# Rework of the norm critical paths: halved last squares with a new `sq_ready` count, earlier pool-norm sums in their own bank, finer `pool_res`, and reordered modulation sums and splits around the norms

A Trainium2 kernel in raw Bass, reviewed for correctness before it was run.

## The reference

~~~python
import jax, jax.numpy as jnp
from jax import lax
import numpy as np
D_MODEL = 2048
BATCH = 1
SEQ = 256
DEPTH = 2
HEAD_DIM = 128
N_HEADS = D_MODEL // HEAD_DIM
N_SB_HEADS = N_HEADS // 2
N_FOX_HEADS = N_HEADS - N_SB_HEADS
Q_BLOCK = 128
POOL_WINDOWS = (2, 4, 8, 16)
N_POOL_GROUPS = len(POOL_WINDOWS)
POOL_GROUP = D_MODEL // N_POOL_GROUPS
D_FF = ((int(8 * D_MODEL / 3) + 255) // 256) * 256
CONV_WIDTH = 3
N_MOD = 6
EPS = 1e-6
N_ATTN_LAYERS = (DEPTH + 1) // 2
N_POOL_LAYERS = DEPTH // 2
kernel_name = "stickbreak_fox_pool_convffn_adaln"
def rms_norm(x, gain):
    xf = x.astype(jnp.float32)
    y = xf * lax.rsqrt(jnp.mean(xf * xf, axis=-1, keepdims=True) + EPS)
    return (y * gain.astype(jnp.float32)).astype(x.dtype)
def modulate(h, shift, scale):
    return h * (1.0 + scale[:, None, :]) + shift[:, None, :]
def attention_mixer(h, w_in, b_forget, w_out):
    B, S, D = h.shape
    proj = h @ w_in
    qkv = proj[..., :3 * D].reshape(B, S, 3, N_HEADS, HEAD_DIM)
    q = qkv[:, :, 0].transpose(0, 2, 1, 3)
    k = qkv[:, :, 1].transpose(0, 2, 1, 3)
    v = qkv[:, :, 2].transpose(0, 2, 1, 3)
    f_logit = proj[..., 3 * D:].astype(jnp.float32) + b_forget.astype(jnp.float32)
    F = jnp.cumsum(jax.nn.log_sigmoid(f_logit), axis=1).transpose(0, 2, 1)
    nb = S // Q_BLOCK
    q_blocks = q.reshape(B, N_HEADS, nb, Q_BLOCK, HEAD_DIM).transpose(2, 0, 1, 3, 4)
    F_blocks = F.reshape(B, N_FOX_HEADS, nb, Q_BLOCK).transpose(2, 0, 1, 3)
    starts = jnp.arange(nb, dtype=jnp.int32) * Q_BLOCK
    s_idx = jnp.arange(S)
    v_sb, v_fx = v[:, :N_SB_HEADS], v[:, N_SB_HEADS:]
    scale = HEAD_DIM ** -0.5
    def block(args):
        qb, Fq, start = args
        t_idx = start + jnp.arange(Q_BLOCK)
        z = jnp.einsum('bhqd,bhkd->bhqk', qb, k).astype(jnp.float32) * scale
        z_sb, z_fx = z[:, :N_SB_HEADS], z[:, N_SB_HEADS:]
        strict = s_idx[None, :] < t_idx[:, None]
        log_rest = jnp.where(strict, jax.nn.log_sigmoid(-z_sb), 0.0)
        log_after = lax.cumsum(log_rest, axis=3, reverse=True) - log_rest
        w_sb = jnp.where(strict, jnp.exp(jax.nn.log_sigmoid(z_sb) + log_after), 0.0)
        o_sb = jnp.einsum('bhqk,bhkd->bhqd', w_sb.astype(v.dtype), v_sb)
        causal = s_idx[None, :] <= t_idx[:, None]
        logits = z_fx + Fq[..., :, None] - F[:, :, None, :]
        p = jax.nn.softmax(jnp.where(causal, logits, -jnp.inf), axis=-1)
        o_fx = jnp.einsum('bhqk,bhkd->bhqd', p.astype(v.dtype), v_fx)
        return jnp.concatenate([o_sb, o_fx], axis=1)
    out = lax.map(block, (q_blocks, F_blocks, starts))
    out = out.transpose(1, 0, 3, 2, 4).reshape(B, S, D)
    return out @ w_out
def pool_mixer(h, w_pool, pool_scale):
    B, S, D = h.shape
    hf = h.astype(jnp.float32).reshape(B, S, N_POOL_GROUPS, POOL_GROUP)
    cs = jnp.cumsum(hf, axis=1)
    pos = jnp.arange(S)
    diffs = []
    for g, w in enumerate(POOL_WINDOWS):
        c_g = cs[:, :, g]
        lagged = jnp.pad(c_g, ((0, 0), (w, 0), (0, 0)))[:, :S]
        count = jnp.minimum(pos + 1, w).astype(jnp.float32)[None, :, None]
        diffs.append((c_g - lagged) / count - hf[:, :, g])
    d = jnp.stack(diffs, axis=2).astype(h.dtype)
    y = jnp.einsum('bsgc,gce->bsge', d, w_pool).reshape(B, S, D)
    return y * pool_scale
def conv_ffn(h, w_up, conv_w, conv_b, w_down):
    S = h.shape[1]
    u = h @ w_up
    up = jnp.pad(u, ((0, 0), (CONV_WIDTH - 1, 0), (0, 0)))
    y = conv_b
    for i in range(CONV_WIDTH):
        y = y + up[:, i:i + S] * conv_w[i]
    a, g = jnp.split(y, 2, axis=-1)
    return (jax.nn.silu(g) * a) @ w_down
def setup_inputs(seed: int = 0) -> dict:
    key = jax.random.key(seed)
    ks = jax.random.split(key, 16)
    n = jax.random.normal
    D, F2 = D_MODEL, 2 * D_FF
    return {
        "x": n(ks[0], (BATCH, SEQ, D), jnp.float32),
        "c": n(ks[1], (BATCH, D), jnp.float32),
        "w_mod": n(ks[2], (DEPTH, D, N_MOD * D), jnp.float32) * (0.5 * D ** -0.5),
        "b_mod": n(ks[3], (DEPTH, N_MOD * D), jnp.float32) * 0.02,
        "norm_gain": 1.0 + 0.1 * n(ks[4], (DEPTH, 2, D), jnp.float32),
        "w_attn_in": n(ks[5], (N_ATTN_LAYERS, D, 3 * D + N_FOX_HEADS), jnp.float32) * D ** -0.5,
        "b_forget": jax.random.uniform(ks[6], (N_ATTN_LAYERS, N_FOX_HEADS), jnp.float32, 1.0, 4.0),
        "w_attn_out": n(ks[7], (N_ATTN_LAYERS, D, D), jnp.float32) * D ** -0.5,
        "w_pool": n(ks[8], (N_POOL_LAYERS, N_POOL_GROUPS, POOL_GROUP, POOL_GROUP), jnp.float32) * POOL_GROUP ** -0.5,
        "pool_scale": 1.0 + 0.1 * n(ks[9], (N_POOL_LAYERS, D), jnp.float32),
        "w_up": n(ks[10], (DEPTH, D, F2), jnp.float32) * D ** -0.5,
        "conv_w": n(ks[11], (DEPTH, CONV_WIDTH, F2), jnp.float32) * CONV_WIDTH ** -0.5,
        "conv_b": n(ks[12], (DEPTH, F2), jnp.float32) * 0.02,
        "w_down": n(ks[13], (DEPTH, D_FF, D), jnp.float32) * D_FF ** -0.5,
        "final_gain": 1.0 + 0.1 * n(ks[14], (D,), jnp.float32),
    }
def reference(x, c, w_mod, b_mod, norm_gain, w_attn_in, b_forget, w_attn_out, w_pool, pool_scale,
              w_up, conv_w, conv_b, w_down, final_gain):
    cond = jax.nn.silu(c)
    for l in range(DEPTH):
        mod = cond @ w_mod[l] + b_mod[l]
        sh1, sc1, g1, sh2, sc2, g2 = jnp.split(mod, N_MOD, axis=-1)
        h = modulate(rms_norm(x, norm_gain[l, 0]), sh1, sc1)
        i = l // 2
        if l % 2 == 0:
            y = attention_mixer(h, w_attn_in[i], b_forget[i], w_attn_out[i])
        else:
            y = pool_mixer(h, w_pool[i], pool_scale[i])
        x = x + g1[:, None, :] * y
        h = modulate(rms_norm(x, norm_gain[l, 1]), sh2, sc2)
        x = x + g2[:, None, :] * conv_ffn(h, w_up[l], conv_w[l], conv_b[l], w_down[l])
    return rms_norm(x, final_gain)
_drawn_inputs = setup_inputs
def setup_inputs(seed=0):
    import zlib
    import numpy as np
    out = dict(_drawn_inputs(seed))
    spreads = {}
    factors = {'conv_b': 7.199}
    for name, (base, spread) in spreads.items():
        noise = np.random.default_rng([zlib.crc32(name.encode()), seed]).standard_normal(out[name].shape)
        drawn = base * np.exp(spread * noise) if base else spread * noise
        out[name] = __import__('jax').numpy.asarray(drawn.astype(out[name].dtype))
    for name, factor in factors.items():
        out[name] = (out[name] * factor).astype(out[name].dtype)
    return out
~~~

## The kernel before

This version passed the check below.

Parts that the change does not touch are left out, as marked.

~~~python
from contextlib import ExitStack
import concourse.bass as bass
from concourse import mybir
ALU = mybir.AluOpType
ACT = mybir.ActivationFunctionType
F32 = mybir.dt.float32
F32R = mybir.dt.float32r
AX_X = mybir.AxisListType.X
P = 128
NEG = -1.0e30
EPS = 1e-6
ds = bass.ds
def decoder_trunk(nc, x, c, w_mod, b_mod, norm_gain, w_attn_in, b_forget, w_attn_out, w_pool,
                  pool_scale, w_up, conv_w, conv_b, w_down, final_gain, out):
    _, SEQ, D = x.shape
    LAYERS = w_mod.shape[0]
    F2 = w_up.shape[2]
    FF = F2 // 2
    NF = b_forget.shape[1]
    HD = 128
    QT = SEQ // P
    KT = D // P
    FT = FF // P
    FT2 = 2 * FT
    assert SEQ == 256 and D == 2048 and LAYERS == 2 and NF == 8 and FT == 44
    SCALE = float(HD) ** -0.5
    NH = D // HD
    NSB = NH - NF
    UNIT_K, UNIT_N = 4, 512
    Q_QKV, Q_OUT, Q_UP, Q_DOWN = 12, 4, 2 * FT // 4, FT // 4
    QUAD_OUT = Q_QKV
    QUAD_FFN = [Q_QKV + Q_OUT, Q_QKV + Q_OUT + Q_UP + Q_DOWN + 1]
    QUAD_POOL = QUAD_FFN[1] - 1
    QUADS = QUAD_FFN[1] + Q_UP + Q_DOWN
    UNITS = 4 * QUADS
    BLOCKS = [(0, 4), (4, 4), (8, 3)]
    G_OUT = Q_QKV
    G_FFN = [G_OUT + 4, G_OUT + 4 + 2 * 11 + 12 + 4]
    G_POOL = G_FFN[1] - 4
    XG = [0, G_OUT, G_FFN[0] + 30, G_POOL, G_FFN[1] + 30]
    CHUNKS = w_mod.shape[2] // 512
    SH1, SC1, G1, SH2, SC2, G2 = [16 * n for n in range(6)]
    with ExitStack() as ctx:
        def sb(name, shape, dt=F32):
            return ctx.enter_context(nc.sbuf_tensor(name, shape, dt))
        def sem(name):
            return ctx.enter_context(nc.semaphore(name))
# ... lines 48 to 81 left out
        ps = ctx.enter_context(nc.psum_tensor("ps", [P, 8, 512], F32))
# ... lines 83 to 96 left out
        GAIN, PSC, FGAIN = 16, 80, 96
        def bank_tile(g2, t):
            return ps[:, 2 * g2 + t // 2, (t % 2) * 256:(t % 2) * 256 + 256]
        def pool_tile(gr, t):
            return bank_tile(2 + gr % 2, t)
        ROWS = [112, 96, 96] + [FT2] * 8
        def added(n, q):
            return n in (1, 2, 4) and q < 3
        ADDED = {k: i + 1 for i, k in enumerate((n, q) for n in (1, 2, 4) for q in range(3))}
        s_c = sem("c_landed")
        s_prm = sem("prm_landed")
        s_x = sem("x_landed")
        s_wf = sem("wf_landed")
        raw_landed = [sem(f"raw_landed{n}") for n in range(4)]
        mod_landed = [sem(f"mod_landed{n}") for n in range(4)]
        consts = sem("consts")
        c_t = sem("c_transposed")
        prm_t = sem("prm_transposed")
        prm_ready = sem("prm_ready")
        x_t = sem("x_transposed")
        x_copied = sem("x_copied")
# ... lines 118 to 167 left out
        SCHED = {}
# ... lines 169 to 179 left out
        ORDER = {"z": 0, "c": 1, "o": 2}
        for v in SCHED.values():
            v.sort(key=lambda s: (ORDER[s[0]], s[1]))
        ALLOC = {}
# ... lines 184 to 203 left out
        OUT_UNITS = [(0, 0), (0, 1), (0, 2), (1, 0), (1, 1), (1, 2), (0, 3), (1, 3)] + \
                    [(cg, ks) for cg in (2, 3) for ks in range(4)]
        def first_chunk(s):
            return 4 * (s % 2) + s // 2
        POS0 = 9
# ... lines 209 to 211 left out
        MOD_SUM = {}
# ... lines 213 to 221 left out
        MODS = {pos: 8 + sum(1 for p in range(pos) if mod_sum_at(p) is not None) for pos in range(64)}
        C_IDENT, C_ONES = 2, 3
        C_MASKS = C_ONES + 6 + 2 + 6
        C_POOL = C_MASKS + sum(1 + (2 << gr) - 1 + 4 + 2 for gr in range(4))
        block = ctx.enter_context(nc.Block())
        @block.sync
        def _(sp):
            def rows(v):
                return v.rearrange("(r p) -> r p", p=P)
            sp.dma_start(prow[0:KT, 0:P], rows(c[0])).then_inc(s_c, 16)
            sp.dma_start(prow[PSC:PSC + KT, 0:P], rows(pool_scale[0])).then_inc(s_prm, 16)
            sp.dma_start(prow[FGAIN:FGAIN + KT, 0:P], rows(final_gain)).then_inc(s_prm, 16)
            sp.dma_start(prow[GAIN:GAIN + 64, 0:P],
                         norm_gain.rearrange("l a (r p) -> (l a r) p", p=P)).then_inc(s_prm, 16)
            for l in range(LAYERS):
                sp.dma_start(prow[0:96, (1 + l) * P:(2 + l) * P], rows(b_mod[l])).then_inc(s_prm, 16)
                for i in range(3):
                    sp.dma_start(prow[0:FT2, CWcol(l, i):CWcol(l, i) + P], rows(conv_w[l, i])).then_inc(s_prm, 16)
                sp.dma_start(prow[0:FT2, CBcol(l):CBcol(l) + P], rows(conv_b[l])).then_inc(s_prm, 16)
            sp.dma_start(x_tok, x[0].rearrange("(a p) n -> p a n", p=P)).then_inc(s_x, 16)
            with nc.allow_non_contiguous_dma("the eight forget columns, the bias on every partition"):
                sp.dma_start(wf[:, :, :], w_attn_in[0, :, 3 * D:3 * D + NF]
                             .rearrange("(k p) n -> p k n", p=P)).then_inc(s_wf, 16)
                sp.dma_start(bfb[:, :], b_forget[0:1, :].to_broadcast([P, NF])).then_inc(s_wf, 16)
            sp.wait_ge(mod_acc, 14)
            def load(q, j, src):
                if not (isinstance(q, int) and q == 0):
                    sp.wait_ge(lo_ready, 8 * q + 2 * j - 6)
                sp.dma_start(raw[:, j % 4, :].rearrange("p (k n) -> p k n", k=UNIT_K),
                             src.rearrange("(k p) n -> p k n", p=P)).then_inc(raw_landed[j % 4], 16)
            for pos in range(48):
# ... lines 253 to 282 left out
            for b in range(8):
                k0, a = 4 * (b // 2), b % 2
                sp.wait_ge(y_cp[b % 2], b // 2 + 1)
                sp.dma_start(out[0, a * P:(a + 1) * P, k0 * P:(k0 + 4) * P],
                             o_tok[:, a, k0 * P:(k0 + 4) * P]).then_inc(s_out, 16)
            sp.wait_ge(s_out, 16 * 8)
        @block.gpsimd
        def _(pool):
# ... lines 291 to 298 left out
            def piece(l, c_all, c_l, j):
                if j < 4:
                    if not (isinstance(c_all, int) and c_all == 0):
                        pool.wait_ge(mod_acc, 14 * c_all + 2 * j - 6)
                elif j == 4:
                    pool.wait_ge(mod_first, 2 * c_all + 2)
                else:
                    pool.wait_ge(mod_acc, 14 * c_all + 2 * j - 8)
                pool.dma_start(mraw[:, j % 4, :, :],
                               w_mod[l, 256 * j:256 * j + 256, ds(512 * c_l, 512)]
# ... lines 309 to 354 left out
        def _(pe):
# ... lines 356 to 389 left out
            def group_slot_free(g):
                pe.wait_ge(bank0_free, g - 1)
                pe.wait_ge(bank1_free, g - 1)
            def mod_sum(c_all, a, o_written):
                pe.wait_ge(mod_added, c_all + 1)
                if not (isinstance(c_all, int) and c_all == 0):
# ... lines 396 to 398 left out
                for t in range(4):
                    i = mm(ps[:, 7, 256 + t:257 + t], macc[:, a, 0, t * P:(t + 1) * P], ones[:, 0:1],
                           start=True, stop=True)
                i.then_inc(mod_red, 1)
            def sum_squares(n, q):
                if added(n, q):
                    pe.wait_ge(sq_added, ADDED[(n, q)])
                else:
                    pe.wait_ge(sq_ready, 4 * n + q + 1)
                last = 1 if added(n, q) else 4
                for t in range(last):
                    i = mm(ps[:, 6, 0:SEQ], ones[:, :], sq[:, q % 2, t, :],
                           start=(q == 0 and t == 0), stop=(q == 3 and t == last - 1))
                i.then_inc(sum_done, 1)
            pe.wait_ge(consts, C_IDENT)
            pe.wait_ge(s_c, 16)
            nc.tensor.transpose(ps[:, 7, 0:KT], prow[0:KT, 0:P], ident[0:KT, 0:KT]).then_inc(c_t, 1)
            pe.wait_ge(s_prm, 16 * (3 + 5 * LAYERS))
            for b in range(11):
                i = nc.tensor.transpose(ps[:, 4 + b // 4, (b % 4) * P:(b % 4) * P + ROWS[b]],
                                        prow[0:ROWS[b], b * P:(b + 1) * P], ident[0:ROWS[b], 0:ROWS[b]])
                if b in (3, 7, 10):
                    i.then_inc(prm_t, 1)
            pe.wait_ge(s_x, 16)
            for b in range(8):
                if b >= 4:
                    pe.wait_ge(x_copied, b - 3)
                for t in range(2):
                    for a in range(QT):
                        k = 2 * b + t
                        i = nc.tensor.transpose(ps[:, b % 4, (2 * t + a) * P:(2 * t + a + 1) * P],
                                                x_tok[:, a, k * P:(k + 1) * P], ident[:, :])
                i.then_inc(x_t, 1)
            pe.wait_ge(prm_ready, 3)
            pe.wait_ge(consts, C_ONES)
            for q in range(4):
                sum_squares(0, q)
            def scores(n):
                pe.wait_ge(bank1_free, 3 * (n // 4) + (2 if n >= 4 else 3))
                if ALLOC[("z", n)] >= 3:
                    pe.wait_ge(att_free, ALLOC[("z", n)] - 2)
                z = att_bank(("z", n))
                k, q = kT[:, n % 4, :], qT[:, n % 4, :]
                if n < NSB:
                    mm(z[:, 0:256], k[:, 0:P], q, start=True, stop=False, skip_group_check=True)
                    i = mm(z[:, 256:384], k[:, P:2 * P], q[:, P:2 * P], start=False, stop=True, skip_group_check=True)
                else:
                    f = n - NSB
# ... lines 447 to 470 left out
            def head_out(n, mods_written):
# ... lines 472 to 480 left out
                pe.wait_ge(mod_ready, mods_written)
                pe.wait_ge(bank1_free, 3 * (n // 4) + 3)
                w = weights_buf(n)
                v0, v1 = (vv[:, a, (n % 4) * HD:(n % 4 + 1) * HD] for a in range(QT))
                mm(out_bank(n), v0, w[:, 0:256], start=True, stop=False)
                mm(out_bank(n)[:, P:256], v1, w[:, 256:384], start=False, stop=True).then_inc(o_done, 1)
            def forget_logits(cq):
                if cq == 0:
                    pe.wait_ge(wf_split, 1)
                    pe.wait_ge(ms_ready, 1)
                pe.wait_ge(hlo_ready, 4 * cq + 4)
                for a in range(QT):
# ... lines 493 to 500 left out
            def forget_sums():
                pe.wait_ge(f_dve, 2)
                mm(ps[:, 6, 0:NF], tri[:, :], nls[:, 0, :], start=True, stop=True)
                mm(ps[:, 6, NF:2 * NF], ones[:, :], nls[:, 0, :], start=True, stop=False)
                mm(ps[:, 6, NF:2 * NF], tri[:, :], nls[:, 1, :], start=False, stop=True).then_inc(f_done, 1)
            def attention_steps(pos):
                if pos == 13:
# ... lines 508 to 524 left out
                    group_slot_free(g)
                if kind == "v":
                    unit_tok(pos // 4, pos % 4, 4 * ks, ks == 0, ks == 3, qkv_slot(g))
                else:
                    unit(pos // 4, pos % 4, 4 * ks, ks == 0, ks == 3, h_hi, h_lo, qkv_slot(g),
                         h_need=0 if hg == 0 else None)
            pe.wait_ge(cond_s, 1)
            mod_sum(0, 1, 0)
            mod_sum(1, 0, 0)
            for pos in range(POS0):
                qkv_product(pos)
                if pos % 3 == 0:
                    forget_logits(pos // 3)
                else:
                    ch = 2 * (pos // 3) + 1 + pos % 3
                    mod_sum(ch, (ch + 1) % 2, 0)
            pe.wait_ge(consts, C_MASKS)
            for pos in range(POS0, 48):
# ... lines 543 to 546 left out
            for n, (cg, ks) in enumerate(OUT_UNITS):
                pos = 48 + n
                attention_steps(pos)
                if n == 9:
                    sum_squares(1, 0)
                if n == 10:
                    sum_squares(1, 1)
                if n == 14:
                    sum_squares(1, 2)
                if ks == 0:
                    group_slot_free(G_OUT + cg)
                pe.wait_ge(o_lo, 4 * (ks + 1))
                unit(QUAD_OUT + n // 4, n % 4, 4 * ks, ks == 0, ks == 3, g_hi, g_lo, cg % 2)
            mod_sum(8 + 15, 0, NH)
            sum_squares(1, 3)
            def mlp(l):
                q, g, nrm = QUAD_FFN[l], G_FFN[l], 2 * l + 1
                ch = 24 if l == 0 else 44
                gi = 11 * l
                for g0, n in BLOCKS:
                    last_block = n == 3
# ... lines 568 to 595 left out
                    else:
                        for cg in range(4):
                            group_slot_free(g + cg)
                            for ks in range(3):
# ... lines 600 to 605 left out
                                unit(q + u // 4, u % 4, 4 * ks, ks == 0, ks == 2, g_hi, g_lo, cg % 2)
                sum_squares(2 * l + 2, 3)
            mlp(0)
            def pool_project(gr):
                group_slot_free(G_POOL + gr)
                pe.wait_ge(hlo_ready, 2 * KT + 4 * gr + 4)
                unit_tok(QUAD_POOL, gr, 4 * gr, True, True, gr % 2)
            def pool_tokens(gr):
                pe.wait_ge(bank0_free, G_POOL + gr + 1)
                pe.wait_ge(bank1_free, G_POOL + gr + 1)
                if gr >= 2:
                    pe.wait_ge(pool_res, gr - 1)
                for t in range(4):
                    z0, z1 = (zs[:, gr % 2, a, t * P:(t + 1) * P] for a in range(QT))
                    o = pool_tile(gr, t)
                    mm(o[:, P:256], z1, pmat[:, gr, 256:384], start=t % 2 == 0, stop=False, skip_group_check=True)
                    i = mm(o, z0, pmat[:, gr, 0:256], start=False, stop=True, skip_group_check=True)
                i.then_inc(pool_y, 1)
            pe.wait_ge(consts, C_POOL)
            pe.wait_ge(mod_ready, 44)
            pool_project(0)
            pool_project(1)
            pool_tokens(0)
            pool_project(2)
            pool_tokens(1)
            pool_project(3)
            pool_tokens(2)
            pool_tokens(3)
            pe.wait_ge(pool_res, 4)
            for q in range(4):
                sum_squares(3, q)
            mlp(1)
            pe.wait_ge(bank1_free, G_FFN[1] + 34)
            for b in range(8):
                a, k0 = b % 2, 4 * (b // 2)
                pe.wait_ge(t_ready, 4 * KT + k0 + 4)
                if b >= 4:
                    pe.wait_ge(y_cp[b % 2], b // 2 - 1)
                for t in range(4):
                    i = nc.tensor.transpose(ps[:, b % 4, t * P:(t + 1) * P],
                                            xT[:, k0 + t, a * P:(a + 1) * P], ident[:, :])
                i.then_inc(y_t, 1)
        @block.scalar
        def _(act):
            def A(o, i, f, **kw):
                return nc.scalar.activation(o, i, f, **kw)
            def split(q, j):
                act.wait_ge(raw_landed[j % 4], 16 * (q + j // 4 + 1))
                for h in range(2):
# ... lines 655 to 659 left out
            def first_products(c_all, a, red):
                act.wait_ge(mod_landed[0], 32 * c_all + 16)
                if red is not None:
                    act.wait_ge(mod_red, red)
                for kk in range(2):
                    A(macc[:, a, kk, :], mraw[:, 0, kk, :], ACT.Copy,
                      scale=cond[:, kk:kk + 1]).then_inc(mod_first, 1)
            def squares(n, q):
                if n == 0:
                    act.wait_ge(x_copied, 2 * (q + 1))
                elif n == 3:
                    act.wait_ge(pool_res, q + 1)
                else:
                    act.wait_ge(bank1_free, XG[n] + q + 1)
                if 4 * n + q >= 2:
                    act.wait_ge(sum_done, 4 * n + q - 1)
                A(sq[:, q % 2, :, :], xT[:, 4 * q:4 * q + 4, :], ACT.Square).then_inc(sq_ready, 1)
            def root(n):
                act.wait_ge(ms_ready, n + 1)
                A(rstd[:, :], rstd[:, :], ACT.Sqrt).then_inc(rt_ready, 1)
            def modulate(n, tiles=range(KT)):
                l, m = n // 2, n % 2
                sh = 96 * l + (SH2 if m else SH1)
# ... lines 683 to 690 left out
            act.wait_ge(c_t, 1)
            A(cond[:, :], ps[:, 7, 0:KT], ACT.Silu).then_inc(cond_s, 1)
            act.wait_ge(cond_s, 1)
            first_products(0, 1, None)
            for b, (n0, n1) in enumerate(((0, 4), (4, 8), (8, 11))):
                act.wait_ge(prm_t, b + 1)
                for k in range(n0, n1):
                    i = A(prm[:, k * P:k * P + ROWS[k]], ps[:, 4 + b, (k - n0) * P:(k - n0) * P + ROWS[k]],
                          ACT.Copy)
                i.then_inc(prm_ready, 1)
            first_products(1, 0, None)
            for b in range(8):
# ... lines 703 to 740 left out
            def attention_steps(pos):
# ... lines 742 to 748 left out
                for kind, n in SCHED.get(pos, []):
                    if kind == "z":
                        (softplus_tail if n < NSB else softmax_exp)(n)
                    elif kind == "c" and n < NSB:
                        stick_weights(n)
                    elif kind == "o":
                        head_hi(n)
            for pos in range(POS0, 64):
                attention_steps(pos)
                for ch, j in mod_at(pos):
                    if j == 0:
                        first_products(ch, (ch + 1) % 2, ch - 1)
                split((pos + 2) // 4, (pos + 2) % 4)
                g = qkv_done(pos)
                if g is not None:
                    hg, kind, _ks = qkv_unit(pos)
                    dst = {"k": kT, "q": qT, "v": vv}[kind].rearrange("p a b -> p (a b)")
                    act.wait_ge(sub_used, 2 * pos + 2)
                    if hg:
                        if kind == "v":
                            act.wait_ge(o_done, 4 * hg)
                        else:
                            act.wait_ge(z_done, 4 * hg)
                    for b, bank_free in enumerate((bank0_free, bank1_free)):
                        A(dst[:, 512 * b:512 * b + 512], ps[:, 2 * qkv_slot(g) + b, :], ACT.Copy,
                          scale=SCALE if kind == "q" else 1.0).then_inc(bank_free, 1)
                n = pos - 48
                if n in (6, 7, 11, 15):
                    squares(1, {6: 0, 7: 1, 11: 2, 15: 3}[n])
            def conv_last_tap(l, used, dst, first_tile, slot, need):
                act.wait_ge(sub_used, used)
                act.wait_ge(gg_ready, need)
                for t in range(4):
                    A(dst[:, t, :], bank_tile(slot, t), ACT.Identity,
                      scale=prm[:, ds(first_tile + CWcol(l, 2) + t, 1)],
                      bias=prm[:, ds(first_tile + CBcol(l) + t, 1)]).then_inc(conv_act, 1)
            def mlp(l):
                q, g, gi = QUAD_FFN[l], G_FFN[l], 11 * l
                ch = 24 if l == 0 else 44
                for g0, n in BLOCKS:
                    with_mod = l == 0 or g0 == 0
                    with act.Fori(0, n) as i:
# ... lines 791 to 800 left out
                        for b in range(2):
                            act.wait_ge((bank0_free, bank1_free)[b], g + 2 * i + 2)
                            A(yg[:, 2 * b:2 * b + 2, :], yg[:, 2 * b:2 * b + 2, :], ACT.Silu).then_inc(silu_done, 1)
                        for b in range(2):
# ... lines 805 to 811 left out
                    if n == 4:
                        with act.Fori(0, 2) as i:
                            for j in range(8):
                                if l == 0 and j % 4 == 0:
                                    a = 1 if j < 4 else 0
                                    first_products(2 * i + (ch + (1 - a)), a, 2 * i + (ch - a))
                                split(q + 2 * i, j + 2)
                        q += 4
                        g += 4
                        if l == 0:
                            ch += 4
                    else:
                        for u in range(12):
                            if l == 0 and u == 0:
                                first_products(ch, 0, ch)
                            if 4 * q + u + 2 < UNITS:
                                split(q + (u + 2) // 4, (u + 2) % 4)
                            if u % 3 == 2:
                                squares(2 * l + 2, u // 3)
            root(1)
            modulate(1)
            mlp(0)
            root(2)
            modulate(2)
            for u in range(4):
                split(QUAD_POOL + (u + 2) // 4, (u + 2) % 4)
                act.wait_ge(sub_used, 8 * QUAD_POOL + 2 * u + 2)
                if u >= 2:
                    act.wait_ge(pool_y, u - 1)
                A(zs[:, u % 2, 0, :], ps[:, 2 * (u % 2), :], ACT.Copy).then_inc(bank0_free, 1)
            for q in range(4):
                squares(3, q)
# ... lines 844 to 847 left out
            for b in range(0, 8, 2):
                act.wait_ge(y_t, b + 1)
                A(o_tok[:, 0, 256 * b:256 * b + 512], ps[:, b % 4, :], ACT.Copy).then_inc(y_cp[0], 1)
        @block.vector
        def _(dve):
            V = nc.vector
            steps = [0]
            def step(ins):
                ins.then_inc(dve_step, 1)
                steps[0] += 1
                dve.wait_ge(dve_step, steps[0])
            def split(q, j):
                for h in range(2):
                    dve.wait_ge(hi_ready, 8 * q + 2 * j + h + 1)
# ... lines 862 to 867 left out
            def piece(c_all, j, a):
                if j:
                    dve.wait_ge(mod_landed[j % 4], 32 * c_all + 16 * (j // 4 + 1))
                    for kk in range(2):
# ... lines 872 to 874 left out
                        else:
                            dve.wait_ge(mod_acc, 14 * c_all + k - 3)
                        V.scalar_tensor_tensor(macc[:, a, kk, :], mraw[:, j % 4, kk, :], cond[:, k:k + 1],
                                               macc[:, a, kk, :], ALU.mult, ALU.add).then_inc(mod_acc, 1)
                if j == 7:
                    dve.wait_ge(mod_acc, 14 * c_all + 14)
                    V.tensor_tensor(macc[:, a, 0, :], macc[:, a, 0, :], macc[:, a, 1, :],
                                    ALU.add).then_inc(mod_added, 1)
            def mod_bias(c_all, l, c_l):
                dve.wait_ge(mod_red, c_all + 1)
                V.tensor_tensor(mods[:, ds(4 * c_l + 96 * l, 4)], ps[:, 7, 256:260],
                                prm[:, ds(P * (1 + l) + 4 * c_l, 4)], ALU.add).then_inc(mod_ready, 1)
            def norm_scale(n):
                dve.wait_ge(sum_done, 4 * n + 4)
                if n:
                    dve.wait_ge(t_ready, n * KT)
                V.tensor_scalar(rstd[:, :], ps[:, 6, 0:SEQ], 1.0 / D, EPS, ALU.mult, ALU.add).then_inc(ms_ready, 1)
            def norm_gain_vec(n, k0=0, k1=KT):
                l, m = n // 2, n % 2
                dve.wait_ge(mod_ready, k1 // 2 if n == 0 else 24 * l + (20 if m else 8))
                sc = 96 * l + (SC2 if m else SC1)
                step(V.tensor_scalar(amul[:, n, k0:k1], mods[:, sc + k0:sc + k1], 1.0, None, ALU.add))
                step(V.tensor_tensor(amul[:, n, k0:k1], amul[:, n, k0:k1],
                                     prm[:, GAIN + KT * n + k0:GAIN + KT * n + k1], ALU.mult))
            def rstd_finish(n):
                dve.wait_ge(rt_ready, n + 1)
                step(V.reciprocal(rstd[:, :], rstd[:, :]))
            def scaled(n, t):
                V.scalar_tensor_tensor(tmpn[:, t % 4, :], xT[:, t, :], amul[:, n, t:t + 1], rstd[:, :],
                                       ALU.mult, ALU.mult).then_inc(t_ready, 1)
            def modulate(n, k0=0, k1=KT):
                l, m = n // 2, n % 2
                sh = 96 * l + (SH2 if m else SH1)
                before = n * KT
                if n == 3:
                    dve.wait_ge(pool_res, 4)
                elif n:
                    dve.wait_ge(bank1_free, XG[n] + 4)
                for t in range(k0, k1 + 2):
                    if t < k1:
                        if t >= 4:
                            dve.wait_ge(hhi_ready, before + t - 3)
# ... lines 917 to 925 left out
            def residual(g, used, slot, gate, tile0):
                dve.wait_ge(sub_used, used)
                dve.wait_ge(bank1_free, g)
                for t in range(4):
                    i = V.scalar_tensor_tensor(xT[:, ds(tile0 + t, 1), :].rearrange("p a n -> p (a n)"),
# ... lines 931 to 933 left out
                    if t % 2:
                        i.then_inc((bank0_free, bank1_free)[t // 2], 1)
            def add_squares(n, q):
                dve.wait_ge(sq_ready, 4 * n + q + 1)
                v = sq[:, q % 2]
                V.tensor_tensor(v[:, 0:2], v[:, 0:2], v[:, 2:4], ALU.add).then_inc(sq_half, 1)
                dve.wait_ge(sq_half, ADDED[(n, q)])
                V.tensor_tensor(v[:, 0], v[:, 0], v[:, 1], ALU.add).then_inc(sq_added, 1)
            dve.wait_ge(cond_s, 1)
            for ch in range(8):
                for j in range(8):
                    piece(ch, j, (ch + 1) % 2)
                    if j == 2 and ch:
                        if ch == 1:
                            dve.wait_ge(prm_ready, 3)
                        mod_bias(ch - 1, 0, first_chunk(ch - 1))
                    if ch == 1 and j == 3:
                        norm_scale(0)
                    if ch == 1 and j == 7:
                        rstd_finish(0)
                    if ch == 2 and j == 0:
                        dve.wait_ge(wf_hi_s, 1)
                        V.tensor_tensor(wf_lo[:, :, :], wf[:, :, :], wf_hi[:, :, :].bitcast(F32),
                                        ALU.subtract).then_inc(wf_split, 1)
                    cq = ch // 2 - 1
# ... lines 959 to 969 left out
            def stick_softplus(n):
# ... lines 971 to 974 left out
                step(V.scalar_tensor_tensor(spn, att_bank(("z", n)), 0.0, att[:, n % 2, :], ALU.max, ALU.add))
                V.tensor_tensor(spn, spn, keep[:, :], ALU.mult).then_inc(sp_ready, 1)
            def stick_exponent(n):
                dve.wait_ge(cum_done, n + 1)
                if n >= 2:
                    dve.wait_ge(o_done, n - 1)
                V.scalar_tensor_tensor(weights_buf(n), att_bank(("z", n)), 0.0, drop[:, :],
                                       ALU.min, ALU.add).then_inc(att_free, 1)
            def softmax_bias(n):
                f = n - NSB
# ... lines 985 to 988 left out
                elif f >= 2:
                    dve.wait_ge(cum_done, NSB)
                V.tensor_tensor(pb, att_bank(("z", n)), dropf[:, :], ALU.add).then_inc(att_free, 1)
                dve.wait_ge(att_free, ALLOC[("z", n)] + 1)
                V.reduce_max(fst[:, 0, f, 0:1], pb[:, 0:P], AX_X)
# ... lines 994 to 997 left out
            def softmax_scale(n):
# ... lines 999 to 1003 left out
                V.tensor_scalar(pb[:, P:384], pb[:, P:384], fst[:, 4, f, 1:2], None,
                                ALU.mult).then_inc(p_ready, 1)
            def take_flipped(n):
                dve.wait_ge(cum_done, n + 1)
# ... lines 1008 to 1013 left out
            def attention_steps(pos):
# ... lines 1015 to 1021 left out
                if pos == 12:
                    dve.wait_ge(f_act, 3)
                    V.scalar_tensor_tensor(nls[:, :, :], fg[:, 0], 0.0, fg[:, 3],
                                           ALU.max, ALU.add).then_inc(f_dve, 1)
                if pos == 13:
                    dve.wait_ge(f_done, 2)
# ... lines 1028 to 1050 left out
            for pos in range(POS0, 64):
                if pos == 14:
                    dve.wait_ge(f_dve, 3)
                attention_steps(pos)
                if mod_sum_at(pos) is not None:
                    mod_bias(mod_sum_at(pos), 0, mod_sum_at(pos))
                for ch, j in mod_at(pos):
                    piece(ch, j, (ch + 1) % 2)
                if pos - 48 in (7, 8, 12):
                    add_squares(1, {7: 0, 8: 1, 12: 2}[pos - 48])
                split((pos + 2) // 4, (pos + 2) % 4)
                n = pos - 48
                if n in (6, 7, 11, 15):
                    cg = {6: 0, 7: 1, 11: 2, 15: 3}[n]
                    if cg == 0:
                        dve.wait_ge(mod_ready, 12)
                    residual(G_OUT + cg, 2 * (pos + 1), cg % 2, gate_at(0, G1), 4 * cg)
            mod_bias(23, 0, 23)
            def conv_taps(l, dst, first_tile, slot, c0):
                for b in range(2):
                    dve.wait_ge(conv_act, c0 + 2 * b + 2)
                    for tap, sh in ((1, 1), (0, 2)):
                        for t in (2 * b, 2 * b + 1):
                            if tap == 0:
                                dve.wait_ge(conv_tap, c0 + t + 1)
                            i = V.scalar_tensor_tensor(
                                dst[:, t, sh:SEQ], bank_tile(slot, t)[:, 0:SEQ - sh],
                                prm[:, ds(first_tile + CWcol(l, tap) + t, 1)], dst[:, t, sh:SEQ],
                                ALU.mult, ALU.add)
                            if tap == 1:
                                i.then_inc(conv_tap, 1)
                    i.then_inc((bank0_free, bank1_free)[b], 1)
            def mlp(l):
                q, g, gi = QUAD_FFN[l], G_FFN[l], 11 * l
                ch = 24 if l == 0 else 44
                gate = gate_at(l, G2)
                for g0, n in BLOCKS:
                    with_mod = l == 0 or g0 == 0
                    last_block = n == 3
                    with dve.Fori(0, n) as i:
# ... lines 1091 to 1101 left out
                        for b in range(2):
                            dve.wait_ge(silu_done, 2 * i + (2 * (gi + g0) + b + 1))
                            dve.wait_ge((bank0_free, bank1_free)[b], g + 2 * i + 1)
                            V.tensor_tensor(yg[:, 2 * b:2 * b + 2, :], yg[:, 2 * b:2 * b + 2, :],
                                            ya[:, 2 * b:2 * b + 2, :], ALU.mult).then_inc(gg_ready, 1)
                        for b in range(2):
                            dve.wait_ge(ghi_ready, 2 * i + (2 * (gi + g0) + b + 1))
# ... lines 1109 to 1138 left out
                    else:
                        for u in range(12):
                            if l == 0 and u == 5:
                                mod_bias(ch, 1, ch - 24)
                            if l == 0 and u < 4:
                                for p in (2 * u, 2 * u + 1):
                                    piece(ch, p, 0)
                            if u in (3, 6, 9):
                                add_squares(2 * l + 2, u // 3 - 1)
                            if 4 * q + u + 2 < UNITS:
                                split(q + (u + 2) // 4, (u + 2) % 4)
                            if u % 3 == 2:
                                cg = u // 3
                                residual(g + cg, 8 * q + 2 * u + 2, cg % 2, gate, 4 * cg)
            norm_scale(1)
            norm_gain_vec(1)
            rstd_finish(1)
            modulate(1)
            dve.sem_inc(gg_ready, 1)
            mlp(0)
            norm_scale(2)
            norm_gain_vec(2)
            rstd_finish(2)
            dve.wait_ge(mod_ready, 24 + 12)
            step(V.tensor_tensor(gps[:, :], mods[:, 96 + G1:96 + G1 + KT], prm[:, PSC:PSC + KT], ALU.mult))
            modulate(2)
            def pool_residual(gr):
                dve.wait_ge(pool_y, gr + 1)
                for t in range(4):
                    k = 4 * gr + t
                    i = V.scalar_tensor_tensor(xT[:, k, :], pool_tile(gr, t), gps[:, k:k + 1], xT[:, k, :],
                                               ALU.mult, ALU.add)
                i.then_inc(pool_res, 1)
            for u in range(4):
                split(QUAD_POOL + (u + 2) // 4, (u + 2) % 4)
                dve.wait_ge(sub_used, 8 * QUAD_POOL + 2 * u + 2)
                if u >= 2:
                    dve.wait_ge(pool_y, u - 1)
                V.tensor_copy(zs[:, u % 2, 1, :], ps[:, 2 * (u % 2) + 1, :]).then_inc(bank1_free, 1)
                if u:
                    pool_residual(u - 1)
# ... lines 1180 to 1186 left out
            rstd_finish(4)
            dve.wait_ge(bank1_free, XG[4] + 4)
            for t in range(KT):
                V.scalar_tensor_tensor(xT[:, t, :], xT[:, t, :], prm[:, FGAIN + t:FGAIN + t + 1], rstd[:, :],
                                       ALU.mult, ALU.mult).then_inc(t_ready, 1)
            for b in range(1, 8, 2):
                dve.wait_ge(y_t, b + 1)
                V.tensor_copy(o_tok[:, 1, 256 * (b - 1):256 * (b - 1) + 512], ps[:, b % 4, :]).then_inc(y_cp[1], 1)
_INS = ["x", "c", "w_mod", "b_mod", "norm_gain", "w_attn_in", "b_forget", "w_attn_out", "w_pool",
        "pool_scale", "w_up", "conv_w", "conv_b", "w_down", "final_gain"]
def kernel(**inputs):
# ... lines 1198 to 1203 left out
    for name in _INS:
        a = np.ascontiguousarray(inputs[name])
        arrays[f"in_{name}"] = a
        args.append(nc.dram_tensor(f"in_{name}", a.shape, mb.dt.from_np(a.dtype), kind="ExternalInput").ap())
    shape = tuple(inputs["x"].shape)
    args.append(nc.dram_tensor("out_0", shape, mb.dt.from_np(np.dtype("float32")), kind="ExternalOutput").ap())
# ... lines 1210 to 1213 left out
~~~

## The change

The change shortens the serial stretch before each RMS norm. The last quarter of squares of norms 1 to 4 is produced in two halves, so the sums on the tensor engine start after the first half. The sums of the norm after the pool mixer move to bank 0, so they can interleave with `pool_tokens(3)`, and `pool_res` counts half groups. Weight splits and modulation sums that the norm does not need are moved behind its last residual, squares or sums, and the first weight load waits a little longer so that the early modulation loads go first.

~~~diff
--- before.py
+++ after.py
@@ -102,8 +102,11 @@
         ROWS = [112, 96, 96] + [FT2] * 8
         def added(n, q):
             return n in (1, 2, 4) and q < 3
         ADDED = {k: i + 1 for i, k in enumerate((n, q) for n in (1, 2, 4) for q in range(3))}
+        SUM_BANK = (6, 6, 6, 0, 6)
+        def sq_count(n, q, h=1):
+            return (4 + 5 * (n - 1) if n else 0) + q + 1 + (h if n and q == 3 else 0)
         s_c = sem("c_landed")
         s_prm = sem("prm_landed")
         s_x = sem("x_landed")
         s_wf = sem("wf_landed")
@@ -242,9 +245,9 @@
             with nc.allow_non_contiguous_dma("the eight forget columns, the bias on every partition"):
                 sp.dma_start(wf[:, :, :], w_attn_in[0, :, 3 * D:3 * D + NF]
                              .rearrange("(k p) n -> p k n", p=P)).then_inc(s_wf, 16)
                 sp.dma_start(bfb[:, :], b_forget[0:1, :].to_broadcast([P, NF])).then_inc(s_wf, 16)
-            sp.wait_ge(mod_acc, 14)
+            sp.wait_ge(mod_acc, 20)
             def load(q, j, src):
                 if not (isinstance(q, int) and q == 0):
                     sp.wait_ge(lo_ready, 8 * q + 2 * j - 6)
                 sp.dma_start(raw[:, j % 4, :].rearrange("p (k n) -> p k n", k=UNIT_K),
@@ -402,13 +405,13 @@
                 i.then_inc(mod_red, 1)
             def sum_squares(n, q):
                 if added(n, q):
                     pe.wait_ge(sq_added, ADDED[(n, q)])
-                else:
-                    pe.wait_ge(sq_ready, 4 * n + q + 1)
                 last = 1 if added(n, q) else 4
                 for t in range(last):
-                    i = mm(ps[:, 6, 0:SEQ], ones[:, :], sq[:, q % 2, t, :],
+                    if not added(n, q) and t % 2 == 0:
+                        pe.wait_ge(sq_ready, sq_count(n, q, t // 2))
+                    i = mm(ps[:, SUM_BANK[n], 0:SEQ], ones[:, :], sq[:, q % 2, t, :],
                            start=(q == 0 and t == 0), stop=(q == 3 and t == last - 1))
                 i.then_inc(sum_done, 1)
             pe.wait_ge(consts, C_IDENT)
             pe.wait_ge(s_c, 16)
@@ -430,8 +433,10 @@
                                                 x_tok[:, a, k * P:(k + 1) * P], ident[:, :])
                 i.then_inc(x_t, 1)
             pe.wait_ge(prm_ready, 3)
             pe.wait_ge(consts, C_ONES)
+            pe.wait_ge(cond_s, 1)
+            mod_sum(0, 1, 0)
             for q in range(4):
                 sum_squares(0, q)
             def scores(n):
                 pe.wait_ge(bank1_free, 3 * (n // 4) + (2 if n >= 4 else 3))
@@ -527,10 +532,8 @@
                     unit_tok(pos // 4, pos % 4, 4 * ks, ks == 0, ks == 3, qkv_slot(g))
                 else:
                     unit(pos // 4, pos % 4, 4 * ks, ks == 0, ks == 3, h_hi, h_lo, qkv_slot(g),
                          h_need=0 if hg == 0 else None)
-            pe.wait_ge(cond_s, 1)
-            mod_sum(0, 1, 0)
             mod_sum(1, 0, 0)
             for pos in range(POS0):
                 qkv_product(pos)
                 if pos % 3 == 0:
@@ -556,10 +559,10 @@
                 if ks == 0:
                     group_slot_free(G_OUT + cg)
                 pe.wait_ge(o_lo, 4 * (ks + 1))
                 unit(QUAD_OUT + n // 4, n % 4, 4 * ks, ks == 0, ks == 3, g_hi, g_lo, cg % 2)
+            sum_squares(1, 3)
             mod_sum(8 + 15, 0, NH)
-            sum_squares(1, 3)
             def mlp(l):
                 q, g, nrm = QUAD_FFN[l], G_FFN[l], 2 * l + 1
                 ch = 24 if l == 0 else 44
                 gi = 11 * l
@@ -613,9 +616,9 @@
             def pool_tokens(gr):
                 pe.wait_ge(bank0_free, G_POOL + gr + 1)
                 pe.wait_ge(bank1_free, G_POOL + gr + 1)
                 if gr >= 2:
-                    pe.wait_ge(pool_res, gr - 1)
+                    pe.wait_ge(pool_res, 2 * gr - 2)
                 for t in range(4):
                     z0, z1 = (zs[:, gr % 2, a, t * P:(t + 1) * P] for a in range(QT))
                     o = pool_tile(gr, t)
                     mm(o[:, P:256], z1, pmat[:, gr, 256:384], start=t % 2 == 0, stop=False, skip_group_check=True)
@@ -629,12 +632,13 @@
             pool_project(2)
             pool_tokens(1)
             pool_project(3)
             pool_tokens(2)
+            sum_squares(3, 0)
+            sum_squares(3, 1)
             pool_tokens(3)
-            pe.wait_ge(pool_res, 4)
-            for q in range(4):
-                sum_squares(3, q)
+            sum_squares(3, 2)
+            sum_squares(3, 3)
             mlp(1)
             pe.wait_ge(bank1_free, G_FFN[1] + 34)
             for b in range(8):
                 a, k0 = b % 2, 4 * (b // 2)
@@ -664,17 +668,19 @@
                 for kk in range(2):
                     A(macc[:, a, kk, :], mraw[:, 0, kk, :], ACT.Copy,
                       scale=cond[:, kk:kk + 1]).then_inc(mod_first, 1)
             def squares(n, q):
+                if 4 * n + q >= 2:
+                    act.wait_ge(sum_done, 4 * n + q - 1)
                 if n == 0:
                     act.wait_ge(x_copied, 2 * (q + 1))
-                elif n == 3:
-                    act.wait_ge(pool_res, q + 1)
-                else:
-                    act.wait_ge(bank1_free, XG[n] + q + 1)
-                if 4 * n + q >= 2:
-                    act.wait_ge(sum_done, 4 * n + q - 1)
-                A(sq[:, q % 2, :, :], xT[:, 4 * q:4 * q + 4, :], ACT.Square).then_inc(sq_ready, 1)
+                halves = ((0, 2), (2, 4)) if n and q == 3 else ((0, 4),)
+                for t0, t1 in halves:
+                    if n == 3:
+                        act.wait_ge(pool_res, 2 * q + t1 // 2)
+                    elif n:
+                        act.wait_ge((bank0_free, bank1_free)[t1 // 2 - 1], XG[n] + q + 1)
+                    A(sq[:, q % 2, t0:t1, :], xT[:, 4 * q + t0:4 * q + t1, :], ACT.Square).then_inc(sq_ready, 1)
             def root(n):
                 act.wait_ge(ms_ready, n + 1)
                 A(rstd[:, :], rstd[:, :], ACT.Sqrt).then_inc(rt_ready, 1)
             def modulate(n, tiles=range(KT)):
@@ -757,9 +763,10 @@
                 attention_steps(pos)
                 for ch, j in mod_at(pos):
                     if j == 0:
                         first_products(ch, (ch + 1) % 2, ch - 1)
-                split((pos + 2) // 4, (pos + 2) % 4)
+                if pos < 63:
+                    split((pos + 2) // 4, (pos + 2) % 4)
                 g = qkv_done(pos)
                 if g is not None:
                     hg, kind, _ks = qkv_unit(pos)
                     dst = {"k": kT, "q": qT, "v": vv}[kind].rearrange("p a b -> p (a b)")
@@ -774,8 +781,9 @@
                           scale=SCALE if kind == "q" else 1.0).then_inc(bank_free, 1)
                 n = pos - 48
                 if n in (6, 7, 11, 15):
                     squares(1, {6: 0, 7: 1, 11: 2, 15: 3}[n])
+            split(16, 1)
             def conv_last_tap(l, used, dst, first_tile, slot, need):
                 act.wait_ge(sub_used, used)
                 act.wait_ge(gg_ready, need)
                 for t in range(4):
@@ -823,12 +831,14 @@
                     else:
                         for u in range(12):
                             if l == 0 and u == 0:
                                 first_products(ch, 0, ch)
-                            if 4 * q + u + 2 < UNITS:
+                            if u < 11 and 4 * q + u + 2 < UNITS:
                                 split(q + (u + 2) // 4, (u + 2) % 4)
                             if u % 3 == 2:
                                 squares(2 * l + 2, u // 3)
+                        if l == 0:
+                            split(q + 3, 1)
             root(1)
             modulate(1)
             mlp(0)
             root(2)
@@ -887,9 +897,9 @@
             def norm_scale(n):
                 dve.wait_ge(sum_done, 4 * n + 4)
                 if n:
                     dve.wait_ge(t_ready, n * KT)
-                V.tensor_scalar(rstd[:, :], ps[:, 6, 0:SEQ], 1.0 / D, EPS, ALU.mult, ALU.add).then_inc(ms_ready, 1)
+                V.tensor_scalar(rstd[:, :], ps[:, SUM_BANK[n], 0:SEQ], 1.0 / D, EPS, ALU.mult, ALU.add).then_inc(ms_ready, 1)
             def norm_gain_vec(n, k0=0, k1=KT):
                 l, m = n // 2, n % 2
                 dve.wait_ge(mod_ready, k1 // 2 if n == 0 else 24 * l + (20 if m else 8))
                 sc = 96 * l + (SC2 if m else SC1)
@@ -906,9 +916,9 @@
                 l, m = n // 2, n % 2
                 sh = 96 * l + (SH2 if m else SH1)
                 before = n * KT
                 if n == 3:
-                    dve.wait_ge(pool_res, 4)
+                    dve.wait_ge(pool_res, 8)
                 elif n:
                     dve.wait_ge(bank1_free, XG[n] + 4)
                 for t in range(k0, k1 + 2):
                     if t < k1:
@@ -942,15 +952,15 @@
             dve.wait_ge(cond_s, 1)
             for ch in range(8):
                 for j in range(8):
                     piece(ch, j, (ch + 1) % 2)
-                    if j == 2 and ch:
-                        if ch == 1:
-                            dve.wait_ge(prm_ready, 3)
+                    if ch == 1 and j == 6:
+                        dve.wait_ge(prm_ready, 3)
+                        mod_bias(0, 0, first_chunk(0))
+                        norm_scale(0)
+                    if ch >= 2 and j == 2:
                         mod_bias(ch - 1, 0, first_chunk(ch - 1))
-                    if ch == 1 and j == 3:
-                        norm_scale(0)
-                    if ch == 1 and j == 7:
+                    if ch == 2 and j == 0:
                         rstd_finish(0)
                     if ch == 2 and j == 0:
                         dve.wait_ge(wf_hi_s, 1)
                         V.tensor_tensor(wf_lo[:, :, :], wf[:, :, :], wf_hi[:, :, :].bitcast(F32),
@@ -1057,16 +1067,17 @@
                 for ch, j in mod_at(pos):
                     piece(ch, j, (ch + 1) % 2)
                 if pos - 48 in (7, 8, 12):
                     add_squares(1, {7: 0, 8: 1, 12: 2}[pos - 48])
-                split((pos + 2) // 4, (pos + 2) % 4)
+                if pos < 63:
+                    split((pos + 2) // 4, (pos + 2) % 4)
                 n = pos - 48
                 if n in (6, 7, 11, 15):
                     cg = {6: 0, 7: 1, 11: 2, 15: 3}[n]
                     if cg == 0:
                         dve.wait_ge(mod_ready, 12)
                     residual(G_OUT + cg, 2 * (pos + 1), cg % 2, gate_at(0, G1), 4 * cg)
-            mod_bias(23, 0, 23)
+            split(16, 1)
             def conv_taps(l, dst, first_tile, slot, c0):
                 for b in range(2):
                     dve.wait_ge(conv_act, c0 + 2 * b + 2)
                     for tap, sh in ((1, 1), (0, 2)):
@@ -1144,17 +1155,20 @@
                                 for p in (2 * u, 2 * u + 1):
                                     piece(ch, p, 0)
                             if u in (3, 6, 9):
                                 add_squares(2 * l + 2, u // 3 - 1)
-                            if 4 * q + u + 2 < UNITS:
+                            if u < 11 and 4 * q + u + 2 < UNITS:
                                 split(q + (u + 2) // 4, (u + 2) % 4)
                             if u % 3 == 2:
                                 cg = u // 3
                                 residual(g + cg, 8 * q + 2 * u + 2, cg % 2, gate, 4 * cg)
+                        if l == 0:
+                            split(q + 3, 1)
             norm_scale(1)
             norm_gain_vec(1)
             rstd_finish(1)
             modulate(1)
+            mod_bias(23, 0, 23)
             dve.sem_inc(gg_ready, 1)
             mlp(0)
             norm_scale(2)
             norm_gain_vec(2)
@@ -1167,9 +1181,10 @@
                 for t in range(4):
                     k = 4 * gr + t
                     i = V.scalar_tensor_tensor(xT[:, k, :], pool_tile(gr, t), gps[:, k:k + 1], xT[:, k, :],
                                                ALU.mult, ALU.add)
-                i.then_inc(pool_res, 1)
+                    if t % 2:
+                        i.then_inc(pool_res, 1)
             for u in range(4):
                 split(QUAD_POOL + (u + 2) // 4, (u + 2) % 4)
                 dve.wait_ge(sub_used, 8 * QUAD_POOL + 2 * u + 2)
                 if u >= 2:
~~~

## The check

The check is the build for the chip, then a run in the instruction-level simulator with its race detector on. The run must end, and the outputs must be finite and agree with the reference within bounds. The ways it can end:

A. it passes
B. a data race: two accesses to the same memory (SBUF, PSUM or DRAM) that nothing orders, a PSUM bank conflict among them
C. a semaphore race: a wait that different increments can meet, or an increment or clear that is not ordered with a wait and can change what the wait sees
D. deadlock or hang: instructions wait on each other for ever, whether the build finds the cycle, the simulator stops, or the run times out
E. NaN or inf turns up in an output or on the way
F. wrong values: finite, but they differ from the reference by more than the check allows
G. a read of memory that was never written or still holds another tile's data, or an access out of bounds
H. the build refuses the kernel: no space, an operand or instruction that the hardware rules do not allow, or a check of the builder such as low-precision accumulation
I. the chip stops the program with an error

## The review, before the run

**`sq_ready`, least trusted.** ACT's `squares(n, q)` now loops over `halves = ((0, 2), (2, 4)) if n and q == 3`, so norms 1 to 4 give five increments each instead of four. The totals after norms 0 to 4 are 4, 9, 14, 19 and 24. `sq_count` gives this correctly: 5 for (1,0), 8 and 9 for (1,3), 10 for (2,0), 15 for (3,0), 20 for (4,0).

PE's `sum_squares` uses it, but only when the quarter is not `added`. The other consumer is DVE's `add_squares`. No hunk touches it, and it still reads `dve.wait_ge(sq_ready, 4 * n + q + 1)`.

- n=1: waits 5, 6, 7 and needs 5, 6, 7. Correct.
- n=2: waits 9, 10, 11 and needs 10, 11, 12. Short by one, because norm 1 already left the count at 9.
- n=4: waits 17, 18, 19 and needs 20, 21, 22. Norm 3 left 19, so all three waits are already met.

Another edge might still order DVE's read after ACT's Square. In the last block of `mlp(0)`, ACT at u=5 does its split and then `squares(2, 1)`, which waits for `bank1_free` from DVE's own `residual`. DVE at u=5 does split then `residual`, and at u=6 calls `add_squares(2, 1)` before its u=6 split. The last `hi_ready` DVE has seen comes from ACT's u=5 split, which precedes the Square. `sq_half` and `sq_added` are DVE's own semaphores.

So nothing orders ACT's write of `sq[:, 1, :, :]` with DVE's `V.tensor_tensor(v[:, 0:2], v[:, 0:2], v[:, 2:4], ALU.add)`. Both become ready when that residual ends, so they overlap in time. At u=3, `piece(ch, 6..7)` delays DVE, but gives no edge either. `sq_added` then also releases PE's sum too early. Every increment of `sq_ready` comes from ACT in program order, so this is a race on SBUF data, not a semaphore race.

**Norm 3 sums in bank 0.** `pool_tokens(3)` uses banks 6 and 7, hence the move. Bank 0 was last written by `pool_project(2)` and read by ACT at u=2. `pool_tokens(2)` waits for `bank0_free` at `G_POOL + 3`, before `sum_squares(3, 0)`. `mlp(1)` writes bank 0 only after modulated h tiles, which depend on `norm_scale(3)`. Safe.

**`pool_res`.** It now counts two per group. `2 * gr - 2` gives 2 and 4; `squares` waits 2, 4, 6, 7, 8; `modulate(3)` waits 8. All match. PE's `sum_squares(3, 1)` before `pool_tokens(3)` needs `pool_residual(1)`, which needs only `pool_y` 2, so there is no cycle.

**Half squares.** `residual` increments `bank0_free` after tile 1 and `bank1_free` after tile 3, which matches the two waits.

**Start-up.** `mod_sum(0, 1, 0)` before the norm 0 sums needs `mod_added` 1, which depends on chunk 0 and `first_products(0, …)`, not on those sums. DVE does `mod_bias(0, …)` and `norm_scale(0)` at chunk 1, j=6, before `mod_added` 2, so bank 7 is read before `mod_sum(1)` rewrites it. `mod_acc` 20 is six updates into chunk 1 and needs no raw load.

**Modulation 23.** `norm_gain_vec(1)` needs `mod_ready` 20; chunk 23 is a gate used later. `first_products(24)` waits `mod_red` 24. The move is safe.

**Splits.** `split(16, 1)` and `split(q + 3, 1)` move on ACT and DVE alike, each issued once; for l=1 the old `UNITS` guard already dropped it.

No new shapes, dtypes or allocations. Without a detector, stale squares would skew `rstd` by finite amounts.

Chances: A 3%, B 89%, C 2%, D 2%, E 1%, F 2%, G 0.5%, H 0.3%, I 0.2%.

Forecast: B

## The result

The version failed with a data race.

~~~text
RaceCondition: Single-core race (core 0)
READ(work) without proper synchronization with prior op WRITE(work) which is Activation instruction #754, but this READ is only synchronized with Activation instructions through #753.
Prior Instruction I-12875 : ACT Activation wait:S[bank1_free]>=47 out=[dt.float32@work_set+4096:[[6144, 128], [1, 1024]]] in=[dt.float32@xT_set:[[4096, 128], [1, 1024]], 0, 1, 0] func=ActivationFunctionType.Square  update:S[sq_ready]++1
Current Instruction I-17930 : DVE TensorTensor wait:S[sq_ready]>=9 out=[dt.float32@work_set+4096:[[6144, 128], [1, 512]]] in=[dt.float32@work_set+4096:[[6144, 128], [1, 512]], dt.float32@work_set+4608:[[6144, 128], [1, 512]]] op=AluOpType.add  update:S[sq_half]++1
~~~

## The repair

A later version passed the same check. Against the failing version:

~~~diff
--- before.py
+++ after.py
@@ -938,19 +938,19 @@
                 dve.wait_ge(bank1_free, g)
                 for t in range(4):
                     i = V.scalar_tensor_tensor(xT[:, ds(tile0 + t, 1), :].rearrange("p a n -> p (a n)"),
                                                bank_tile(slot, t), gate(tile0 + t),
                                                xT[:, ds(tile0 + t, 1), :].rearrange("p a n -> p (a n)"),
                                                ALU.mult, ALU.add)
                     if t % 2:
                         i.then_inc((bank0_free, bank1_free)[t // 2], 1)
             def add_squares(n, q):
-                dve.wait_ge(sq_ready, 4 * n + q + 1)
+                dve.wait_ge(sq_ready, sq_count(n, q))
                 v = sq[:, q % 2]
                 V.tensor_tensor(v[:, 0:2], v[:, 0:2], v[:, 2:4], ALU.add).then_inc(sq_half, 1)
                 dve.wait_ge(sq_half, ADDED[(n, q)])
                 V.tensor_tensor(v[:, 0], v[:, 0], v[:, 1], ALU.add).then_inc(sq_added, 1)
             dve.wait_ge(cond_s, 1)
             for ch in range(8):
                 for j in range(8):
                     piece(ch, j, (ch + 1) % 2)
                     if ch == 1 and j == 6:
~~~

## Why

**The fault.** The change makes `squares(n, q)` on the scalar engine increment `sq_ready` twice when `n and q == 3`. Norms 1 to 4 now add five increments each, where they added four before. After norms 0 to 4 the count is 4, 9, 14, 19 and 24.

The new helper `sq_count` follows this, and PE's `sum_squares` was moved to it. The vector engine also waits on `sq_ready`, and that line kept the old arithmetic:

`dve.wait_ge(sq_ready, 4 * n + q + 1)`

- Norm 1 waits for 5, 6, 7. These are still right, because the extra increment comes only at q=3.
- Norm 2 waits for 9, 10, 11 and needs 10, 11, 12.
- Norm 4 waits for 17, 18, 19 and needs 20, 21, 22.

Norm 2 is one short at each of these three quarters. All three waits of norm 4 are already met by norm 3's total of 19.

**From the lines to the message.** The tool's write is an ACT Square with `wait:S[bank1_free]>=47`. `XG[2]` is `G_FFN[0] + 30` = 16 + 30 = 46, so 47 is `XG[n] + q + 1` for n=2, q=0. The tool's read is a DVE add with `wait:S[sq_ready]>=9`, which is `4 * 2 + 0 + 1`, so it is `add_squares(2, 0)`. Both touch `work_set+4096`. The write covers 1024 elements, and the add reads two runs of 512. That fits `sq[:, 0]` and its two halves.

In the last block of `mlp(0)`, both engines do their split at u=2. DVE then runs `residual`, which brings `bank1_free` to the value ACT's Square waits for. DVE goes on to u=3, does two `piece` calls, and reaches `add_squares(2, 0)`. Its wait for 9 was met when the second half of `squares(1, 3)` finished.

`bank1_free` orders DVE before ACT, which is the wrong direction. The `hi_ready` waits of the u=2 split reach ACT work placed before the Square. That agrees with "only synchronized with Activation instructions through #753" while the Square is #754. The printed lines do not confirm which instruction #753 is.

**The repair.** It changes one line:

`dve.wait_ge(sq_ready, sq_count(n, q))`

With q below 3 the `h` term adds nothing. Norm 2 now waits for 10, 11, 12, norm 4 for 20, 21, 22, and norm 1 still for 5, 6, 7. Each value is reached exactly when the Square that fills the buffer completes, since every increment comes from ACT in program order.

This cures the fault rather than silencing the check: the wait now names the event it depends on. It also mends PE, whose `added` quarters wait on `sq_added` and so inherited the early start. The later version passed the same check with no other line changed. So the bank 0 sums, the finer `pool_res` count, the moved splits and the moved `mod_bias(23, 0, 23)` had no part in the failure.

**Not settled.** The run stopped at norm 2, quarter 0. The same fault at quarters 1 and 2 of norm 2 and at quarters 0 to 2 of norm 4 follows from the arithmetic and the same order of calls, but was not run separately. Whether the early add would actually have read stale data in the simulator's timing, and how far the output would have moved, is not shown.

## On a chip

Yes, it could do harm: the skill page "Trainium Architecture — The Big Picture" states that engines run independently, meet only through semaphores, and that unsynchronised access to the same memory is a real hazard. The vector engine could add old squares, or have its partial sum overwritten by the Square, and `rstd` would then be wrong; the skill pages name no error that such a race in SBUF would raise. How often the timing would allow this was not run on a chip.

## The review in hindsight

The review named the fault and the letter. The deciding step was to list every user of `sq_ready` once its count per norm had changed, and to notice that "No hunk touches it" holds for `add_squares`. The line "n=2: waits 9, 10, 11 and needs 10, 11, 12" gave the very wait value that the tool later printed.

The second useful step was not to stop at the wrong count. The review asked whether some other edge still ordered the two engines, and ruled out `bank1_free` by its direction and `hi_ready` by its place before the Square. That supported a race rather than a harmless leftover. Noting that all increments come from one engine in program order kept it apart from a semaphore race.

It traced u=5 and u=6, while the tool stopped at the earlier pair u=2 and u=3. The review covered that pair in one sentence, "At u=3, `piece(ch, 6..7)` delays DVE, but gives no edge either", and the result agrees.

## What to carry to other kernels

When a change alters how often a semaphore is incremented, list every wait on that semaphore on every engine and recompute each threshold, including waits in functions that the diff does not touch. A wait whose stale threshold is too low does not itself hang; it can pass early, and sometimes only from a later trip on, as here where norm 1 still matched and norm 2 did not. Then check whether any other wait orders the same two accesses in the right direction. Putting the count in one helper that every waiter calls, as the repair does with `sq_count`, helps to keep the waits in step, as long as the helper itself follows the increments.
